# A change to a kernel

A Trainium2 kernel in raw Bass. Each change is traced through the code before it is run; then its result is given, and at the end why.

## The inputs

From the reference program:

~~~python
D_MODEL = 1024
BATCH = 1
SEQ = 512
DEPTH = 2
MIX_WIDTH = D_MODEL
MLA_HEADS = 8
MLA_NOPE_DIM = 64
MLA_ROPE_DIM = 32
MLA_V_DIM = 64
MLA_Q_LORA = 384
MLA_KV_LORA = 256
MLA_WIDTH = MLA_HEADS * MLA_V_DIM
ROPE_THETA = 10000.0
Q_BLOCK = 128
CONV_CH = MIX_WIDTH - MLA_WIDTH
CONV_GROUPS = 8
CONV_K = 31
IN_COLS = MLA_Q_LORA + MLA_KV_LORA + MLA_ROPE_DIM + 2 * CONV_CH
D_FF = 2816
FFN_CONV_K = 3
EPS = 1e-6
DEPTH_2 = 1
HEAD_DIM = 64
N_HEADS = D_MODEL // HEAD_DIM
NSA_HEADS = N_HEADS // 2
SWA_HEADS = N_HEADS - NSA_HEADS
NSA_KV = 2
NSA_GROUP = NSA_HEADS // NSA_KV
SWA_KV = 2
SWA_GROUP = SWA_HEADS // SWA_KV
MIX_WIDTH_2 = (NSA_HEADS + SWA_HEADS) * HEAD_DIM
SWA_WINDOW = 128
NSA_WINDOW = 512
CMP_LEN = 32
CMP_STRIDE = 16
CMP_HIDDEN = 256
SLC_BLOCK = 64
SLC_TOPK = 16
NSA_BRANCHES = 3
BAND_QBLOCK = 128
SLC_QCHUNK = 64
CONV_WIDTH = 3
RMS_EPS = 1e-6
NEG = -1e30
BIG = 1e9
IN_WIDTH = int(sum(IN_SIZES))
IN_SPLITS = [int(v) for v in np.cumsum(IN_SIZES)[:-1]]
def setup_inputs(seed=0):
    out = dict(first_inputs(seed))
    for name, value in second_inputs(seed + 1).items():
        if name != "x":
            out[name + "_2"] = value
    return out
def setup_inputs(seed=0):
    import zlib
    import numpy as np
    out = dict(_drawn_inputs(seed))
    spreads = {}
    factors = {'g_mix': 5.745,
     'g_q': 8.0,
     'g_kv': 8.0,
     'g_conv_ln': 4.236,
     'b_conv_ln': 3.011,
     'g_ffn': 3.615,
     'b_dw_ffn': 2.997,
     'swa_sinks_2': 5.153,
     'conv_b_2': 3.495,
     'b_dw_conv': 3.233}
    for name, (base, spread) in spreads.items():
        noise = np.random.default_rng([zlib.crc32(name.encode()), seed]).standard_normal(out[name].shape)
        drawn = base * np.exp(spread * noise) if base else spread * noise
        out[name] = __import__('jax').numpy.asarray(drawn.astype(out[name].dtype))
    for name, factor in factors.items():
        out[name] = (out[name] * factor).astype(out[name].dtype)
    return out
~~~

## The kernel

This version passes the check below. Parts that the changes do not touch are left out, as marked.

~~~python
import concourse.bass as bass
from concourse import mybir
from contextlib import ExitStack, contextmanager
import numpy as np
P = 128
D, SEQ, DEPTH = 1024, 512, 2
KD = D // P
NT = SEQ // P
EPS = 1e-6
H, NOPE, ROPE, VD = 8, 64, 32, 64
HQ = NOPE + ROPE
QL, KVL = 384, 256
KQ, KKV = QL // P, KVL // P
# ... lines 14 to 18 left out
FF = 2816
KF = FF // P
RAW = 4
SPL = 2
SLAB = 1024
S_IN = 0
S_UQ = S_IN + 2 * KC + KQ + KKV + 1
S_UKV = S_UQ + H // 2
S_O = S_UKV + 2
S_UP = S_O + KD
S_DN = S_UP + 2 * KF
DN_K = (6, 6, 5, 5)
SLABS = S_DN + 4 * KD
GROUPS = SLABS // RAW
assert SLABS % RAW == 0 and sum(DN_K) == KF
Q_CQ = KQ
Q_CKV = Q_CQ + KKV
Q_MEAN = Q_CKV + KC - 2
# ... lines 37 to 44 stand in the diff
O_ORDER = (6, 7, 0, 1, 2, 3, 4, 5)
C_GMIX, C_GFFN, C_GQ, C_GKV, C_BCONV, C_GLN, C_BLN, C_BFFN, C_W0 = 0, 8, 16, 19, 21, 25, 29, 33, 77
C_CONV = 128
TAPS_ALONE = 8
def tap_order():
    left = {c: 0 for c in range(KC)}
    order = [(0, k) for k in range(TAPS_ALONE)]
    left[0] = TAPS_ALONE
    for c in range(1, KC):
        while left[c - 1] < TAPS:
            order += [(c - 1, left[c - 1]), (c, left[c])]
            left[c - 1], left[c] = left[c - 1] + 1, left[c] + 1
    return order + [(KC - 1, k) for k in range(left[KC - 1], TAPS)]
# ... lines 58 to 60 left out
LCOLS = 384
# ... lines 62 to 65 left out
C2_APRE, C2_APOST, C2_NSA, C2_SWA, C2_FPRE, C2_FPOST, C2_FIN, C2_BFFN = (
    C2, C2 + 8, C2 + 16, C2 + 20, C2 + 24, C2 + 32, C2 + 40, C2 + 48)
C2_W0, C2_W1, C2_W2, C2_PE = C2 + 128, C2 + 172, C2 + 256, C2 + 300
# ... lines 69 to 76 left out
JS = CL // 2
S2_O = S2_CMP + 2 * JS // 4
S2_UP = S2_O + KD
S2_DN = S2_UP + 2 * KF
G2 = DEPTH * GROUPS
SC_CMP, SC_SLC, SC_WIN, SC_SWA = range(4)
PAIRS = H2 // 2
# ... lines 84 to 100 left out
        self.sem, self.before, self.per = sem, before, per
    def at(self, layer, n):
        return layer * self.per + (n + self.before)
class Link:
    def __init__(self, eng, sem):
        self.eng, self.sem, self.base, self.n, self.total = eng, sem, 0, 0, 0
# ... lines 107 to 112 left out
    def loop(self, trips, per):
        outer, before = self.base + self.n, self.total
        with self.eng.Fori(0, trips) as i:
            self.base, self.n = i * per + outer, 0
            yield i
            assert self.total - before == per, (self.total - before, per)
        self.base, self.n, self.total = outer + trips * per, 0, before + trips * per
def build(nc, A, out):
# ... lines 121 to 123 left out
    with ctx:
# ... lines 125 to 130 left out
        h_hi = sb("h_hi", [P, KD, SEQ], f32r)
        h_lo = sb("h_lo", [P, KD, SEQ], f32r)
        raw = sb("raw", [P, RAW, SLAB])
        w_hi = sb("w_hi", [P, SPL, SLAB], f32r)
        w_lo = sb("w_lo", [P, SPL, SLAB], f32r)
        const = sb("const", [P, KCOLS])
        cols = sb("cols", [P, C2 + LCOLS])
# ... lines 138 to 141 left out
        ones = sb("ones", [P, P])
# ... lines 143 to 146 left out
        tz = sb("tz", [P, 4, SEQ])
        ssq = sb("ssq", [P, SEQ])
        sq = sb("sq", [P, SEQ])
        rstd = sb("rstd", [P, 2, SEQ])
        zr = sb("zr", [P, 2, SEQ])
# ... lines 152 to 165 left out
        def at(name, shape, off, dt=f32):
            n = int(np.prod(shape[1:])) * 4
            assert off + n <= ARENA, (name, off + n)
            return nc.alloc_sbuf_tensor_at(name, shape, dt, offset=A0 + off)
        KB = 1024
        x_in = at("x_in", [P, NT, D], 0)
        rows = at("rows", [P, 9, P], 16 * KB)
        pos_i = at("pos_i", [P, SEQ], 24 * KB, i32)
# ... lines 174 to 180 stand in the diff
        craw = at("craw", [P, KQ + KKV, SEQ], 0)
        c_hi = at("c_hi", [P, KQ + KKV, SEQ], 10 * KB, f32r)
# ... lines 183 to 185 left out
        qT = at("qT", [P, H, SEQ], 30 * KB)
        kT = at("kT", [P, H, SEQ], 46 * KB)
        vN = at("vN", [P, NT, H * VD], 62 * KB)
# ... lines 189 to 192 left out
        a_hi = at("a_hi", [P, KF, SEQ], 0, f32r)
# ... lines 194 to 209 left out
        hidc = at("hidc", [P, 2, CHID], 65 * KB)
        pr2 = at("pr2", [P, 3, 2, SEQ], 54 * KB)
# ... lines 212 to 218 stand in the diff
        w2k = at("w2k", [P, 2, 2 * HD2], 86 * KB)
        w2v = at("w2v", [P, 2, HD2], 87 * KB)
        mixg = nc.alloc_sbuf_tensor_at("mixg", [P, KD, SEQ], f32, offset=H_HI)
        x_out = nc.alloc_sbuf_tensor_at("x_out", [P, NT, D], f32, offset=H_HI + KD * SEQ * 4)
        bank = [ctx.enter_context(nc.psum_tensor(f"bank{i}", [P, SEQ], f32)) for i in range(8)]
        STAT = bank[7]
        VG_B = bank[4], bank[5], bank[1], bank[2]
# ... lines 226 to 231 stand in the diff
        raw_ready = [sem(f"raw_ready{i}") for i in range(RAW)]
        def tally(name, before=0, per=0):
            return Tally(sem(name), before, per)
        hi_ready = tally("hi_ready", 0, SLABS)
        lo_ready = tally("lo_ready", RAW, SLABS)
        slab_used = tally("slab_used", 0, SLABS)
        loaded = [sem(f"loaded{i}") for i in range(3)]
# ... lines 239 to 245 stand in the diff
        fixed = tally("fixed")
        fixed_p = tally("fixed_p")
        x_done = tally("x_done", KD, 2 * KD)
        ssq_done = tally("ssq_done", 1, Q_DN)
        sum_hi, sum_lo = tally("sum_hi", 0, 7), tally("sum_lo", 0, 7)
        stat_done = tally("stat_done", 0, 6)
        rstd_done = tally("rstd_done", 0, 5)
# ... lines 253 to 256 left out
        op_lo = tally("op_lo", KD, 2 * KD + KQ + KKV)
# ... lines 258 to 292 left out
        zr_done = tally("zr_done", 0, 2 * KF)
        z_done = tally("z_done", 4, 2 * KF)
# ... lines 295 to 308 left out
        vg_ready = [sem(f"vg_ready{i}") for i in range(RAW)]
# ... lines 310 to 312 left out
        kv_mm, kv_done = tally("kv_mm"), tally("kv_done")
        cs_mm, cs_sub, cs_exp = tally("cs_mm"), tally("cs_sub"), tally("cs_exp")
# ... lines 315 to 321 stand in the diff
        d_in, d_uq, d_ukv, d_o, d_up, d_dn = (kview(A[n]) for n in ("w_in", "w_uq", "w_ukv", "w_o", "w_up", "w_down"))
        d_in2, d_out2, d_up2, d_dn2 = (kview(A[n]) for n in ("w_in_2", "w_out_2", "w_up_2", "w_down_2"))
# ... lines 324 to 348 left out
        def parts(n0, k, n):
            return tuple(w[:, n0 % SPL, 0:k * n].rearrange("p (k n) -> p k n", k=k) for w in (w_hi, w_lo))
# ... lines 351 to 446 left out
        def _(pe):
            mm = nc.tensor.matmul
            def mm3(o, w, m, start, stop):
                (wh, wl), (mh, ml) = w, m
                mm(o, wh, mh, start=start, stop=False)
                mm(o, wh, ml, start=False, stop=False)
                return mm(o, wl, mh, start=False, stop=stop)
            def slab_ready(g, n0):
                pe.wait_ge(lo_ready.sem, g * RAW + (n0 + 1 + lo_ready.before))
            def sum_parts(L, n, of, slot, to=None, start=True, stop=True):
                pe.wait_ge(sum_lo.sem, sum_lo.at(L, n + 1))
                to = STAT if to is None else to
                mm(to[:, :], ones_r[:, :], of[:, slot, 0, :], start=start, stop=False)
                last = mm(to[:, :], ones_r[:, :], of[:, slot, 1, :], start=False, stop=stop)
                if stop:
                    last.then_inc(stat_done.sem, 1)
            def sums(L, n_ready, n_free):
                pe.wait_ge(ssq_done.sem, ssq_done.at(L, n_ready - 1))
                if n_free is not None:
                    pe.wait_ge(rstd_done.sem, rstd_done.at(L, n_free))
                mm(STAT[:, :], ones[:, :], ssq[:, :], start=True, stop=False)
                pe.wait_ge(ssq_done.sem, ssq_done.at(L, n_ready))
                mm(STAT[:, :], ones[:, :], sq[:, :], start=False, stop=True).then_inc(stat_done.sem, 1)
# ... lines 470 to 477 left out
            for c in range(KD):
                if c >= 4:
                    pe.wait_ge(x_done.sem, c - 3)
                for t in range(NT):
                    last = nc.tensor.transpose(bank[c % 4][:, t * P:(t + 1) * P], x_in[:, t, c * P:(c + 1) * P], eye)
                last.then_inc(setup_t.sem, 1)
            turn_rows(0)
# ... lines 485 to 493 stand in the diff
                        pe.wait_ge(op_lo.sem, op_lo.at(L, k0 + n + 1))
                    last = mm3(bank[s][:, :], (w[0][:, k, :], w[1][:, k, :]), (h_hi[:, k, :], h_lo[:, k, :]),
                               n == 0, n == KD - 1)
                last.then_inc(slab_used.sem, 1)
            def up(g, L, i, s0, order):
                for s in range(4):
                    up_slab(g, L, i, s, s0, order, None)
            def down(g, L, i, s0, xn, behind=None):
                for s in range(8):
                    m = s // 4
                    slab_ready(g, s0 + s)
                    if s % 4 == 0:
                        pe.wait_ge(x_done.sem, x_done.at(L, i * 2 + (xn + m - 1)))
# ... lines 507 to 512 left out
                    last.then_inc(slab_used.sem, 1)
# ... lines 514 to 762 left out
            def scores2(u):
                b, c, t = UNITS[u]
                q, k = {SC_SLC: (qn, "ks"), SC_WIN: (qn, "kw"), SC_SWA: (qx, "kx")}[b]
                k0, n = keys_of(b, t)
# ... lines 767 to 795 left out
            def values2(u):
                b, c, t = UNITS[u]
                k0, n = keys_of(b, t)
# ... lines 799 to 837 left out
            pe.wait_ge(op_lo.sem, op_lo.at(N, PAIRS))
            for m in range(KD):
# ... lines 840 to 843 left out
                if m == 7:
                    pe.wait_ge(rstd_done.sem, rstd_done.at(N, 4))
                last = out_part(m, 0, 0, PAIRS)
                if m % 2 == 1:
                    last.then_inc(slab_used.sem, 1)
                if m == 2:
                    pe.wait_ge(y_done.sem, y_done.at(N, 8))
                    pe.wait_ge(rstd_done.sem, rstd_done.at(N, 3))
                    sum_parts(N, SUM_NSA, s_nsa, 0)
            for i, m in enumerate(O_ORDER):
                if i % 2 == 0:
                    slab_ready(G2, S2_O + 4 + i // 2)
                for k in range(PAIRS):
                    if i == 0:
# ... lines 858 to 896 stand in the diff
            def turn_x(n):
                t, b = divmod(n, 2)
# ... lines 899 to 903 left out
            pe.wait_ge(x_done.sem, x_done.at(N, 2 * KD))
            pe.wait_ge(zr_done.sem, zr_done.at(N, 2 * KF))
            down(G2 + KD - 2, N, KD // 2 - 1, S2_DN, 2 * KD, lambda s: turn_x(s))
# ... lines 907 to 910 left out
            def turn_ahead(t):
                for c in range(KD - 1):
                    last = turn_mix(t, c)
                    if c == 3:
# ... lines 915 to 921 stand in the diff
                tok = slice(t * P, (t + 1) * P)
                mm(STAT[:, t:t + 1], ssq[:, tok], ones[:, 0:1], start=True, stop=False)
                last = mm(STAT[:, t:t + 1], tz[:, 3, tok], ones[:, 0:1], start=False, stop=True)
# ... lines 925 to 935 left out
        def _(act):
            A_ = nc.scalar.activation
            link = Link(act, act_link)
# ... lines 939 to 952 stand in the diff
            def log_exp_table():
                nc.scalar.preload_act_table_set("natural_log_exp_and_others")
            def inv_root(L, n_stat, n, width, table=False, eps=True):
                if table:
                    log_exp_table()
                act.wait_ge(stat_done.sem, stat_done.at(L, n_stat))
                link(A_(rstd[:, n % 2, :], STAT[:, :], ACT.Ln, bias=epsc[:, :] if eps else 0.0, scale=1.0 / width))
                A_(rstd[:, n % 2, :], rstd[:, n % 2, :], ACT.Exp, scale=-0.5).then_inc(rstd_done.sem, 1)
            def sum_high(to, slot, src):
                A_(to[:, slot, 0, :], src, ACT.Copy).then_inc(sum_hi.sem, 1)
            def op_high(L, n, dst, c):
                act.wait_ge(op_f.sem, op_f.at(L, n + 1))
                A_(dst, tz[:, c % 4, :], ACT.Copy).then_inc(op_hi.sem, 1)
            def gain_high(L, n_x, m, gain):
                act.wait_ge(x_done.sem, x_done.at(L, n_x))
                A_(h_hi[:, m, :], x[:, m, :], ACT.Copy, scale=gain).then_inc(op_hi.sem, 1)
            def col_rows(b, n_turn):
                act.wait_ge(setup_t.sem, n_turn)
                A_(cols[:, b * LCOLS:(b + 1) * LCOLS], bank[4 + b][:, 0:LCOLS], ACT.Copy).then_inc(cols_done.sem, 1)
            log_exp_table()
            act.wait_ge(fixed.sem, 1)
            for t in range(NT):
# ... lines 975 to 977 left out
                A_(sq_in[:, :], x_in[:, t, :], ACT.Square, accum_out=r_in[:, t:t + 1]).then_inc(in_done.sem, 1)
            act.wait_ge(in_done.sem, NT)
            nc.scalar.preload_act_table(ACT.Sin)
# ... lines 981 to 985 left out
            for c in range(KD):
                if c == KD // 2:
                    split(0, 0, 0)
                act.wait_ge(x_done.sem, c + 1)
                A_(h_hi[:, c, :], x[:, c, :], ACT.Copy, scale=cols[:, C_GMIX + c:C_GMIX + c + 1]).then_inc(op_hi.sem, 1)
            split(0, 0, 1)
            A_(lc[:, :], cols[:, 0:LCOLS], ACT.Copy).then_inc(lc_done.sem, 1)
# ... lines 993 to 1004 stand in the diff
                        ch = i * 2 + (j + (s % 2) * KF)
                        A_(tz[:, s, :], zr[:, s % 2, :], ACT.Identity, bias=c_b(ch), scale=c_w1(ch)).then_inc(z1_done.sem, 1)
                    act.wait_ge(z_done.sem, z_done.at(L, i * 4 + (2 * j + 1)))
                    A_(tz[:, 2 * j, :], tz[:, 2 * j, :], fn).then_inc(g_done.sem, 1)
                    act.wait_ge(af_done.sem, af_done.at(L, i * 2 + (j + 1)))
                    A_(a_hi[:, bass.ds(i * 2 + j, 1), :], tz[:, 2 * j + 1:2 * j + 2, :], ACT.Copy).then_inc(ah_done.sem, 1)
            with link.loop(DEPTH, 5) as L:
                g = L * GROUPS
                for i, (kind, j) in enumerate(IN_ORDER):
                    if i == 0:
                        act.wait_ge(ssq_done.sem, ssq_done.at(L, 0))
                        sum_high(s_in, 0, ssq[:, :])
                    if i == 1:
                        act.wait_ge(stat_done.sem, stat_done.at(L, 1))
                        act.wait_ge(s2_done.sem, s2_done.at(L, 0))
                        link(A_(zr[:, 1, :], STAT[:, :], ACT.Ln, bias=epsc[:, :], scale=1.0 / D))
                        A_(zr[:, 0, :], zr[:, 1, :], ACT.Exp, scale=-0.5).then_inc(rstd_done.sem, 1)
                        A_(zr[:, 1, :], zr[:, 1, :], ACT.Exp, bias=lneb[:, :]).then_inc(ve_done.sem, 1)
                    if i == I_CQ:
                        act.wait_ge(ssq_done.sem, ssq_done.at(L, Q_CQ))
                        sum_high(s_in, 1, ssq[:, :])
                    if i == I_CKV:
                        act.wait_ge(ssq_done.sem, ssq_done.at(L, Q_CKV))
                        sum_high(s_in, 0, ssq[:, :])
                    split(L, g, S_IN + i + SPL)
                    if kind == "c":
                        act.wait_ge(slab_used.sem, g * RAW + (S_IN + i + 1))
                    if kind == "g":
                        act.wait_ge(gr_done.sem, gr_done.at(L, j + 1))
                        A_(tz[:, j % 2, :], tz[:, j % 2, :], ACT.Sigmoid).then_inc(sig_done.sem, 1)
# ... lines 1035 to 1141 left out
                for i, m in enumerate(O_ORDER):
# ... lines 1143 to 1147 left out
                    if i >= 4:
                        act.wait_ge(ssq_done.sem, ssq_done.at(L, Q_VAR + max(1, i - 4)))
                    A_(tz[:, i % 4, :], x[:, m, :], ACT.Square).then_inc(xs_done.sem, 1)
                act.wait_ge(ssq_done.sem, ssq_done.at(L, Q_O))
# ... lines 1152 to 1157 left out
                with act.Fori(0, KD // 2) as i:
                    for s in range(8):
                        split(L, g + i * 2, S_DN + s + SPL)
                        if s % 4 == 3:
                            m = s // 4
                            xm = x[:, bass.ds(i * 2 + m, 1), :]
                            act.wait_ge(x_done.sem, x_done.at(L, i * 2 + (KD + m + 1)))
                            A_(h_hi[:, bass.ds(i * 2 + m, 1), :], xm, ACT.Copy, scale=lc[:, bass.ds(i * 2 + (m + C_GNX), 1)])\
                                .then_inc(op_hi.sem, 1)
                            act.wait_ge(s2_done.sem, s2_done.at(L, i * 2 + (m - 1)))
                            A_(zr[:, m:m + 1, :], xm, ACT.Square, scale=cols[:, bass.ds(i * 2 + (m + C2_FIN), 1)]).then_inc(xf_done.sem, 1)
                act.wait_ge(gfa_done.sem, 1)
                act.wait_ge(op_lo.sem, op_lo.at(L, KQ + KKV + 2 * KD))
# ... lines 1171 to 1183 stand in the diff
            for i, (kind, j, _) in enumerate(T_ORDER):
                if i == 0:
                    act.wait_ge(ssq_done.sem, ssq_done.at(N, 0))
                    sum_high(s_two, 0, ssq[:, :])
                    act.wait_ge(s2_done.sem, s2_done.at(N, 0))
                    sum_high(s_two, 1, ssq2[:, :])
# ... lines 1190 to 1195 left out
                dst = vc_raw[:, :] if kind == "vc" else tz[:, (i - 1) % 2, :]
                A_(dst, bank[i % 4][:, :], ACT.Copy, scale=sc).then_inc(rc_done.sem, 1)
# ... lines 1198 to 1201 left out
                if i == 1:
                    act.wait_ge(m2_done.sem, 1)
                    link(A_(zr[:, 1, :], zr[:, 0, :], ACT.Ln, bias=epsc[:, :], scale=1.0 / D))
                    A_(zr[:, 1, :], zr[:, 1, :], ACT.Exp, scale=-0.5).then_inc(rstd_done.sem, 1)
                if i == 6:
                    act.wait_ge(rcol_mm.sem, 1)
                    A_(r_in[:, :], bank[6][:, 0:NT], ACT.Copy).then_inc(rcol_done.sem, 1)
                    A_(r_neg[:, :], bank[6][:, 0:NT], ACT.Copy, scale=-1.0).then_inc(rcol_done.sem, 1)
                if i in (8, 11):
                    t = i // 11
                    act.wait_ge(xe_f.sem, t + 1)
                    A_(xe_hi[:, t, :, :], xe[:, t, :, :], ACT.Copy).then_inc(xe_h.sem, 1)
# ... lines 1214 to 1220 left out
            for t in range(NT):
                A_(gates[:, t * NG:(t + 1) * NG], VG_B[t][:, 2 * P:2 * P + NG], ACT.Exp,
                   scale=r_neg[:, t:t + 1]).then_inc(gate_exp.sem, 1)
# ... lines 1224 to 1239 left out
            for s in range(len(UNITS) + 2):
# ... lines 1241 to 1251 left out
                if s == 1:
                    for n in range(2 * NT):
                        e, t = divmod(n, NT)
                        act.wait_ge(ct_mm.sem, n + 1)
                        A_(ct_all[0:NC, :, t, e, :], CT_B[n % 2][0:NC, :].rearrange("p (c n) -> p c n", c=PAIRS),
                           ACT.Copy).then_inc(ct_done.sem, 1)
                if s >= 2:
# ... lines 1259 to 1263 left out
                    for j in range(0, n, 2):
# ... lines 1265 to 1267 left out
                        A_(pt2[:, u % 2, 2 * j:2 * j + w, :], bank[4 + hv % 2][:, 0:w * P].rearrange("p (k n) -> p k n", n=P),
                           ACT.Copy).then_inc(pt_done.sem, 1)
                if s == U_MID + 6:
                    inv_root(N, 3, 0, H2 * HD2)
                if 0 <= s - (U_MID + 7) < PAIRS:
                    c = s - (U_MID + 7)
                    op_high(N, c, h_hi[:, PAIRS + c, :], c)
            split(N, G2, S2_O + SPL)
            act.wait_ge(ssq_done.sem, ssq_done.at(N, 2 * (PAIRS + 1)))
            sum_high(s_nsa, 0, ssq[:, :])
            inv_root(N, 4, 1, H2 * HD2)
            for c in range(PAIRS):
                if c == 2:
                    split(N, G2, S2_O + 1 + SPL)
                op_high(N, PAIRS + c, h_hi[:, c, :], c % 2)
            for n in range(2, 4):
                split(N, G2, S2_O + n + SPL)
            for i, m in enumerate(O_ORDER):
# ... lines 1286 to 1305 stand in the diff
            with act.Fori(0, KD // 2 - 1) as i:
                for s in range(8):
                    split(N, i * 2 + G2, S2_DN + s + SPL)
            for s in range(8):
                if s < 8 - SPL:
                    split(N, G2 + KD - 2, S2_DN + s + SPL)
                act.wait_ge(xt_t.sem, s + 1)
                A_(x_out[:, s // 2, s % 2 * SEQ:(s % 2 + 1) * SEQ], bank[s % 4][:, :], ACT.Copy).then_inc(xt_done.sem, 1)
            log_exp_table()
            act.wait_ge(x_done.sem, x_done.at(N, 3 * KD))
            A_(tz[:, 3, :], zr[:, 1, :], ACT.Square).then_inc(last_sq.sem, 1)
            act.wait_ge(col_stat.sem, 1)
            link(A_(r_in[:, :], STAT[:, 0:NT], ACT.Ln, bias=epsc[:, :], scale=1.0 / D))
            A_(r_in[:, :], r_in[:, :], ACT.Exp, scale=-0.5).then_inc(col_root.sem, 1)
        @block.vector
        def _(dve):
# ... lines 1322 to 1325 left out
            def split(g, n0):
                dve.wait_ge(hi_ready.sem, g * RAW + (n0 + 1))
                for dst, src in split_aps(g, n0):
                    last = v.tensor_tensor(dst(w_lo), src(raw), dst(w_hi).bitcast(f32), ALU.subtract)
                last.then_inc(lo_ready.sem, 1)
# ... lines 1331 to 1343 left out
            def sum_low(L, n, to, slot, src):
                dve.wait_ge(sum_hi.sem, sum_hi.at(L, n + 1))
                v.tensor_tensor(to[:, slot, 1, :], src, to[:, slot, 0, :].bitcast(f32), ALU.subtract).then_inc(sum_lo.sem, 1)
# ... lines 1347 to 1377 left out
            for c in range(KD):
                dve.wait_ge(setup_t.sem, c + 1)
                v.tensor_copy(x[:, c, :], bank[c % 4][:, :]).then_inc(x_done.sem, 1)
            def low_in(c):
                dve.wait_ge(op_hi.sem, c + 1)
                v.scalar_tensor_tensor(h_lo[:, c, :], x[:, c, :], cols[:, C_GMIX + c:C_GMIX + c + 1], h_hi[:, c, :].bitcast(f32),
                                       ALU.mult, ALU.subtract).then_inc(op_lo.sem, 1)
# ... lines 1385 to 1390 left out
            v.tensor_tensor(ssq[:, :].rearrange("p (t n) -> p t n", t=NT), eye.rearrange("p (o n) -> p o n", o=1).to_broadcast([P, NT, P]),
                            r_in[:, :].rearrange("p (t o) -> p t o", o=1).to_broadcast([P, NT, P]), ALU.mult).then_inc(ssq_done.sem, 1)
            split(0, 1)
            dve.wait_ge(trig_sin.sem, 1)
            link(v.tensor_scalar(trig[:, :], trig[:, :], const[:, K_SIGN:K_SIGN + 1], None, ALU.mult))
# ... lines 1396 to 1409 stand in the diff
                            a, b = max(0, -sh), SEQ - max(0, sh)
                            ins = v.scalar_tensor_tensor(tz[:, s, a:b], zr[:, s % 2, a + sh:b + sh], tap(n, ch), tz[:, s, a:b],
                                                         ALU.mult, ALU.add)
                            if n == 0:
                                link(ins)
                            else:
                                ins.then_inc(z_done.sem, 1)
                    dve.wait_ge(g_done.sem, g_done.at(L, i * 2 + (j + 1)))
                    dve.wait_ge(z_done.sem, z_done.at(L, i * 4 + (2 * j + 2)))
                    v.tensor_tensor(tz[:, 2 * j + 1, :], tz[:, 2 * j, :], tz[:, 2 * j + 1, :], ALU.mult).then_inc(af_done.sem, 1)
                    dve.wait_ge(ah_done.sem, ah_done.at(L, i * 2 + (j + 1)))
                    v.tensor_tensor(a_lo[:, bass.ds(i * 2 + j, 1), :], tz[:, 2 * j + 1:2 * j + 2, :],
                                    a_hi[:, bass.ds(i * 2 + j, 1), :].bitcast(f32), ALU.subtract).then_inc(al_done.sem, 1)
            def down2(g, i, splits):
                for s in range(8):
                    if s < splits:
                        split(g, S2_DN + s + SPL)
# ... lines 1427 to 1433 stand in the diff
                        v.tensor_scalar(dst, zr[:, m, :], cols[:, bass.ds(i * 2 + (m + C2_FPOST), 1)], None, ALU.mult)\
                            .then_inc(mixg_done.sem, 1)
            with link.loop(DEPTH, 2 + KC + H // 2 + 2 * KF) as L:
# ... lines 1437 to 1441 left out
                def conv(n, upto=KC * TAPS):
                    for idx in range(taps[0], min(taps[0] + n, upto)):
# ... lines 1444 to 1449 left out
                        else:
                            dve.wait_ge(tap_done.sem, tap_done.at(L, TAP_ORDER.index((c, k - 1)) + 1))
# ... lines 1452 to 1707 left out
            for s in range(len(UNITS) + 4):
# ... lines 1709 to 1736 left out
                if 0 <= c <= PAIRS:
                    if c == 0:
                        dve.wait_ge(rstd_done.sem, rstd_done.at(N, 3))
# ... lines 1740 to 1743 left out
            split(G2, S2_O + SPL)
            sum_low(N, SUM_NSA, s_nsa, 0, ssq[:, :])
            dve.wait_ge(rstd_done.sem, rstd_done.at(N, 4))
            for c0 in (0, 2):
                dve.wait_ge(op_lo.sem, op_lo.at(N, PAIRS + c0))
                op_gen(N, PAIRS + c0, 2, yn[:, c0:c0 + 2, :], lambda c: cols[:, C2_NSA + c0 + c:C2_NSA + c0 + c + 1],
# ... lines 1750 to 1775 stand in the diff
            dve.wait_ge(col_root.sem, 1)
            for t in range(NT):
                for b in range(2):
                    dve.wait_ge(out_t.sem, OUT_T[t][b])
                    o = x_out[:, t, b * SEQ:(b + 1) * SEQ]
                    v.scalar_tensor_tensor(o, bank[OUT_B[t][b]][:, :], r_in[:, t:t + 1], o, ALU.mult, ALU.add).then_inc(out_c.sem, 1)
        @block.gpsimd
        def _(pool):
# ... lines 1784 to 1786 left out
            def first(a, b, op):
                p.tensor_tensor(ssq[:, :], a, b, op).then_inc(ssq_done.sem, 1)
            def add(a, n):
                pool.wait_ge(ssq_done.sem, n)
                p.tensor_tensor(ssq[:, :], ssq[:, :], a, ALU.add).then_inc(ssq_done.sem, 1)
            def square(chunk, n):
                pool.wait_ge(ssq_done.sem, n)
                link(p.tensor_tensor(sq[:, :], chunk, chunk, ALU.mult))
                p.tensor_tensor(ssq[:, :], ssq[:, :], sq[:, :], ALU.add).then_inc(ssq_done.sem, 1)
            def square_last(chunk, n):
                pool.wait_ge(ssq_done.sem, n)
                p.tensor_tensor(sq[:, :], chunk, chunk, ALU.mult).then_inc(ssq_done.sem, 1)
            def zero(L, stat):
                pool.wait_ge(stat_done.sem, stat_done.at(L, stat))
                one = ones[:, 0:1].to_broadcast([P, SEQ])
                first(one, one, ALU.subtract)
            def squares(L, n0, count, chunk, ready, stat, whole):
                zero(L, stat)
                for c in range(count):
                    ready(c)
                    (square if whole or c < count - 1 else square_last)(chunk(c), ssq_done.at(L, n0 + c))
# ... lines 1808 to 1811 left out
            def squares_down(L, chunk, stat, n0, nx, last):
                if last:
                    one = ones[:, 0:1].to_broadcast([P, SEQ])
                    link(p.tensor_tensor(ssq2[:, :], one, one, ALU.subtract))
                zero(L, stat)
                with link.loop(KD // 2 - 1, 2) as i:
                    for m in range(2):
                        pool.wait_ge(x_done.sem, x_done.at(L, i * 2 + (nx + m + 1)))
                        square(chunk(i, m), ssq_done.at(L, i * 2 + (n0 + m)))
                        if last:
                            scaled(L, i, m)
                for c in range(KD - 2, KD - (not last)):
                    pool.wait_ge(x_done.sem, x_done.at(L, nx + c + 1))
                    square(chunk(KD // 2 - 1, c % 2), ssq_done.at(L, n0 + c))
                    if last:
                        scaled(L, KD // 2 - 1, c % 2)
            pool.wait_ge(fixed.sem, 1)
            with link.loop(DEPTH, KD + 1) as L:
# ... lines 1830 to 1843 left out
                def whole(c):
                    pool.wait_ge(tap_done.sem, tap_done.at(L, TAP_ORDER.index((c, TAPS - 1)) + 1))
                pool.wait_ge(stat_done.sem, stat_done.at(L, 3))
# ... lines 1847 to 1852 left out
                pool.wait_ge(stat_done.sem, stat_done.at(L, 4))
                pool.wait_ge(cenq_done.sem, cenq_done.at(L, 2))
                first(tz[:, 0, :], tz[:, 1, :], ALU.add)
                for c in range(2, KC):
                    pool.wait_ge(cenq_done.sem, cenq_done.at(L, c + 1))
                    add(tz[:, c, :], ssq_done.at(L, Q_MEAN + c - 1))
                pool.wait_ge(stat_done.sem, stat_done.at(L, 5))
                pool.wait_ge(xs_done.sem, xs_done.at(L, 2))
                first(tz[:, 0, :], tz[:, 1, :], ALU.add)
                for c in range(2, KD):
                    pool.wait_ge(xs_done.sem, xs_done.at(L, c + 1))
                    add(tz[:, c % 4, :], ssq_done.at(L, Q_VAR + c - 1))
                squares_down(L, lambda i, m: x[:, bass.ds(i * 2 + m, 1), :].rearrange("p a n -> p (a n)"), 6, Q_O + 1, KD, True)
            N = DEPTH
# ... lines 1867 to 1875 stand in the diff
        "cmp_w2_2", "swa_sinks_2", "ffn_pre_norm_2", "ffn_post_norm_2", "w_up_2", "conv_w_2", "conv_b_2",
        "w_down_2"]
# ... lines 1878 to 1913 left out
~~~

## The check

Each version is built for the chip and then run in the instruction-level simulator with its race detector on. The run must end, and the outputs must be finite and agree with the reference within bounds. A version can fail by a data race, a semaphore race, a deadlock, NaN or inf, wrong values, a read of memory that it has not written, or a refusal by the build. The simulator fills memory that was never written with NaN and refuses most reads of bytes that still belong to an earlier tile. The race detector takes semaphore waits and drains, with what follows from them, as order. Queue order serves between TensorE's matmuls and transposes, except in the row-tile case below; on another engine it does not order a compute instruction's write after an earlier compute instruction's read, whatever the distance. It also counts as data races, when nothing orders them, two engines on one PSUM bank and 32-partition quadrant, reads included; two matmuls from different row tiles of one tiling mode into one bank and quadrant; and two Pool instructions in which different Q7 cores both read or both write the same 16 partitions, the cores being counted from each operand's start partition. A wait on an engine's compute instruction covers its earlier compute instructions. Most reads of SBUF or PSUM bytes last written under another tensor's name are refused, padding included.

## Change 1, to the kernel above

~~~diff
--- before.py
+++ after.py
@@ -37,8 +37,11 @@
 Q_VAR = Q_MEAN + KC - 1
 Q_O = Q_VAR + KD - 1
 Q_DN = Q_O + KD + 1
+Q2_MIX = 2 * (H // 2 + 1) + KD - 2
+Q2_PRE = Q2_MIX + KD - 1
+Q2_DN = Q2_PRE + 1
 SUM_IN, SUM_CQ, SUM_CKV, SUM_MEAN, SUM_LAST, SUM_VAR, SUM_FFN = range(7)
-SUM_FIN, SUM_NSA = 1, 2
+SUM_FIN, SUM_NSA, SUM_MIX, SUM_PRE = 1, 2, 3, 4
 IN_ORDER = [("a", 0), ("g", 0), ("a", 1), ("g", 1), ("c", 0), ("c", 1), ("c", 2), ("c", 3), ("c", 4),
             ("a", 2), ("g", 2), ("a", 3), ("g", 3), ("r", 0)]
 I_CQ, I_CKV = 7, 9
@@ -174,7 +177,9 @@
         ang = at("ang", [P, SEQ], 26 * KB)
         turns = at("turns", [P, SEQ], 28 * KB)
         sq_in = at("sq_in", [P, D], 30 * KB)
-        xsq = at("xsq", [P, 4, SEQ], 54 * KB)
+        xsq = at("xsq", [P, KD, SEQ], 54 * KB)
+        w_first = at("w_first", [P, 3, 2, SLAB], 16 * KB, f32r)
+        s_mix = at("s_mix", [P, 2, 2, SEQ], 70 * KB, f32r)
         csq = at("csq", [P, 4, SEQ], 54 * KB)
         s_in = at("s_in", [P, 2, 2, SEQ], 30 * KB, f32r)
         s_at = at("s_at", [P, 2, 2, SEQ], 12 * KB, f32r)
@@ -212,7 +217,6 @@
         pt2 = at("pt2", [P, 2, 2 * NT, P], 66 * KB)
         cs = at("cs", [P, 2, NT * PAIRS, NC], 28 * KB)
         mixp = at("mixp", [P, KD, SEQ], 0)
-        mix = at("mix", [P, KD, SEQ], 68 * KB)
         hid = at("hid", [P, 4, 2 * NC], 84 * KB)
         kcT = at("kcT", [P, 2 * NC], 85 * KB)
         vcn = at("vcn", [P, KV2 * HD2], 85 * KB + 512)
@@ -226,6 +230,7 @@
         C_B, CT_B = (bank[4], bank[5]), (bank[6], bank[7])
         S2_B = ((bank[0], bank[1]), (bank[2], bank[3]))
         S_B, T_B, O_B = ((bank[4], bank[5]), (bank[2], bank[7])), (bank[6], bank[0]), (bank[1], bank[3])
+        FIRST_B, FIRST_ENDS = (4, 5, 6, 3), (3, 0, 1, 2)
         OUT_B = ((0, 1), (2, 3), (4, 6), (0, 1))
         OUT_T = ((1, 4), (2, 5), (3, 6), (7, 8))
         UQ_B, K_B, V_B = ((0, 1), (2, 3), (4, 5), (0, 6)), (4, 2), (0, 1, 3, 6)
@@ -239,7 +244,7 @@
         x_loaded = [sem(f"x_loaded{t}") for t in range(NT)]
         rows_ready = [sem(f"rows_ready{i}") for i in range(DEPTH + 1)]
         in_done, mixsq_done = tally("in_done"), tally("mixsq_done")
-        xsq_done, xsq_used = tally("xsq_done"), tally("xsq_used")
+        xsq_done = tally("xsq_done")
         setup_t = tally("setup_t")
         cols_done = tally("cols_done")
         trig_arg, trig_sin, trig_done = tally("trig_arg"), tally("trig_sin"), tally("trig_done")
@@ -315,7 +320,7 @@
         ct_mm, ct_done = tally("ct_mm"), tally("ct_done")
         coef_done, o2_even = tally("coef_done"), tally("o2_even")
         op2 = tally("op2")
-        mix_done, mixp_done = tally("mix_done"), tally("mixp_done")
+        mixp_done = tally("mixp_done")
         act_link, dve_link, pool_link = sem("act_link"), sem("dve_link"), sem("pool_link")
         def kview(ap):
             return ap.rearrange("l (k p) n -> p (l k) n", p=P)
@@ -485,9 +490,10 @@
             pe.wait_ge(fixed.sem, 1)
             for b in range(1, DEPTH + 1):
                 turn_rows(b)
-            def up_slab(g, L, i, s, s0, order, k0, between=None):
+            def up_slab(g, L, i, s, s0, order, k0, between=None, free=False):
                 slab_ready(g, s0 + s)
-                pe.wait_ge(z_done.sem, z_done.at(L, i * 4 + (s - 3)))
+                if not free:
+                    pe.wait_ge(z_done.sem, z_done.at(L, i * 4 + (s - 3)))
                 w = parts(s0 + s, KD, P)
                 for n, k in enumerate(order):
                     if k0 is not None:
@@ -858,39 +864,34 @@
                         pe.wait_ge(op_lo.sem, op_lo.at(N, PAIRS + k + 1))
                     last = out_part(m, 1, k, k + 1)
                 last.then_inc(o2_even.sem if i % 2 == 0 else slab_used.sem, 1)
-            n_mix = 2 * (PAIRS + 1) + KD - 1
-            pe.wait_ge(ssq_done.sem, ssq_done.at(N, n_mix - 1))
             pe.wait_ge(rstd_done.sem, rstd_done.at(N, 4))
-            mm(STAT[:, :], ones[:, :], ssq[:, :], start=True, stop=False)
-            pe.wait_ge(ssq_done.sem, ssq_done.at(N, n_mix))
-            mm(STAT[:, :], ones[:, :], sq[:, :], start=False, stop=False)
-            for c in range(2):
-                pe.wait_ge(mixsq_done.sem, c + 1)
-                last = mm(STAT[:, :], ones[:, :], xsq[:, c, :], start=False, stop=c == 1)
-            last.then_inc(stat_done.sem, 1)
-            pe.wait_ge(rstd_done.sem, rstd_done.at(N, 5))
-            w = [parts(S2_UP + s, KD, P) for s in range(2)]
-            for s in range(2):
-                slab_ready(G2, S2_UP + s)
-                pe.wait_ge(z_done.sem, z_done.at(N, s - 3))
+            sum_parts(N, SUM_MIX, s_mix, 0, stop=False)
+            pe.wait_ge(mixsq_done.sem, KD)
+            mm(STAT[:, :], ones[:, :], xsq[:, KD - 1, :], start=False, stop=True).then_inc(stat_done.sem, 1)
             def up_chunk(s, k):
-                last = mm3(bank[s][:, :], (w[s][0][:, k, :], w[s][1][:, k, :]), (h_hi[:, k, :], h_lo[:, k, :]),
+                w = parts(S2_UP + s, KD, P) if s == 3 else [w_first[:, s, x, :].rearrange("p (k n) -> p k n", k=KD) for x in range(2)]
+                if k == 0:
+                    slab_ready(G2, S2_UP + s)
+                if s in (0, 3):
+                    pe.wait_ge(op_lo.sem, op_lo.at(N, KD + k + 1))
+                last = mm3(bank[FIRST_B[s]][:, :], (w[0][:, k, :], w[1][:, k, :]), (h_hi[:, k, :], h_lo[:, k, :]),
                            k == 0, k == KD - 1)
                 if k == KD - 1:
                     last.then_inc(slab_used.sem, 1)
-            for k in range(KD):
-                pe.wait_ge(xsq_done.sem, k + 1)
-                last = mm(STAT[:, :], ones[:, :], xsq[:, k % 4, :], start=k == 0, stop=k == KD - 1)
-                last.then_inc(xsq_used.sem if k < KD - 1 else stat_done.sem, 1)
-                pe.wait_ge(op_lo.sem, op_lo.at(N, KD + k + 1))
-                up_chunk(0, k)
-                if k >= 4:
-                    up_chunk(1, k - 4)
-            for k in range(KD - 4, KD):
-                up_chunk(1, k)
-            for s in range(2, 4):
-                up_slab(G2, N, 0, s, S2_UP, range(KD), None)
-            with pe.Fori(1, KF // 2) as i:
+            for k in range(KD - 2):
+                for s in range(4):
+                    up_chunk(s, k)
+            for s in FIRST_ENDS:
+                for k in range(KD - 2, KD):
+                    up_chunk(s, k)
+                if s == 1:
+                    pe.wait_ge(rstd_done.sem, rstd_done.at(N, 5))
+                    sum_parts(N, SUM_PRE, s_mix, 1)
+            for s in range(4):
+                if s == 3:
+                    pe.wait_ge(zr_done.sem, zr_done.at(N, 4))
+                up_slab(G2 + 1, N, 1, s, S2_UP, range(KD), None, free=True)
+            with pe.Fori(2, KF // 2) as i:
                 up(i + G2, N, i, S2_UP, range(KD))
             with pe.Fori(0, KD // 2 - 1) as i:
                 down(i * 2 + G2, N, i, S2_DN, 2 * KD)
@@ -915,7 +916,7 @@
                         last.then_inc(out_t.sem, 1)
             turn_ahead(0)
             turn_ahead(1)
-            pe.wait_ge(ssq_done.sem, ssq_done.at(N, 2 * (PAIRS + 1) + 2 * KD - 1))
+            pe.wait_ge(ssq_done.sem, ssq_done.at(N, Q2_DN + KD - 1))
             pe.wait_ge(rstd_done.sem, rstd_done.at(N, 6))
             pe.wait_ge(last_sq.sem, 1)
             for t in range(NT):
@@ -939,14 +940,14 @@
             act.wait_ge(fixed_p.sem, 1)
             for dst, src in ROWS[0]:
                 act.dma_start(dst, src).then_inc(rows_ready[0], 16)
-            def split(L, g, n0):
+            def split(L, g, n0, after=None):
                 act.wait_ge(raw_ready[n0 % RAW], (g + (n0 // RAW + 1)) * 16)
                 if isinstance(g, int) and g == G2 and S2_V <= n0 < S2_CMP:
                     act.wait_ge(vg_ready[n0 % RAW], 16 * (len(VG_COLS) - 1))
                 if not isinstance(g, int) and S_UKV <= n0 < S_O:
                     act.wait_ge(ukv_ready[n0 - S_UKV], (L + 1) * 16)
                 if n0 >= SPL:
-                    act.wait_ge(slab_used.sem, g * RAW + (n0 - SPL + 1))
+                    act.wait_ge(slab_used.sem, g * RAW + (n0 - SPL + 1 if after is None else after))
                 for dst, src in split_aps(g, n0):
                     last = A_(dst(w_hi), src(raw), ACT.Copy)
                 last.then_inc(hi_ready.sem, 1)
@@ -993,12 +994,11 @@
             col_rows(1, KD + 2)
             col_rows(2, KD + 3)
             act.wait_ge(cols_done.sem, 3)
-            def up(g, L, i, s0, c_w1, c_b, fn, table=None):
+            def up(g, L, i, s0, c_w1, c_b, fn, ahead=False):
                 for j in range(2):
                     for s in (2 * j, 2 * j + 1):
-                        split(L, g, s0 + s + SPL)
-                        if s == 0 and table is not None:
-                            nc.scalar.preload_act_table(table)
+                        if not ahead:
+                            split(L, g, s0 + s + SPL)
                         act.wait_ge(zr_done.sem, zr_done.at(L, i * 4 + (s + 1)))
                         if s == 2 * j:
                             act.wait_ge(al_done.sem, al_done.at(L, i * 2 + (j - 1)))
@@ -1171,13 +1171,10 @@
                 A_(lc[:, :], cols[:, bass.ds((L + 1) * LCOLS, LCOLS)], ACT.Copy).then_inc(lc_done.sem, 1)
                 log_exp_table()
             N = DEPTH
-            def squares_ring(nx, gains):
-                for c in range(KD):
-                    act.wait_ge(x_done.sem, x_done.at(N, nx + c + 1))
-                    if c >= 4:
-                        act.wait_ge(xsq_used.sem, c - 3)
-                    A_(xsq[:, c % 4, :], x[:, c, :], ACT.Square).then_inc(xsq_done.sem, 1)
-                    gain_high(N, nx + c + 1, c, cols[:, gains + c:gains + c + 1])
+            def split_first(s):
+                n0 = S2_UP + s
+                act.wait_ge(raw_ready[n0 % RAW], (G2 + (n0 // RAW + 1)) * 16)
+                A_(w_first[:, s, 0, :], raw[:, n0 % RAW, :], ACT.Copy).then_inc(hi_ready.sem, 1)
             def step2(n0):
                 split(N, G2, n0 + SPL)
                 act.wait_ge(slab_used.sem, G2 * RAW + n0 + 1)
@@ -1286,20 +1283,30 @@
                 if i % 2 == 0:
                     act.wait_ge(o2_even.sem, i // 2 + 1)
                 else:
-                    if i < KD - 1:
+                    if i < 5:
                         split(N, G2, S2_O + 4 + i // 2 + SPL)
                     act.wait_ge(slab_used.sem, G2 * RAW + S2_O + 4 + i // 2 + 1)
-                if i >= KD - 2:
-                    A_(xsq[:, i - (KD - 2), :], bank[m][:, :], ACT.Square).then_inc(mixsq_done.sem, 1)
-                A_(mix[:, m, :], bank[m][:, :], ACT.Copy).then_inc(mix_done.sem, 1)
-                act.wait_ge(mix_done.sem, i + 1)
-                A_(mixp[:, m, :], mix[:, m, :], ACT.Copy, scale=cols[:, C2_APOST + m:C2_APOST + m + 1]).then_inc(mixp_done.sem, 1)
-            split(N, G2, S2_O + KD - 1 + SPL)
+                A_(xsq[:, i, :], bank[m][:, :], ACT.Square).then_inc(mixsq_done.sem, 1)
+                A_(mixp[:, m, :], bank[m][:, :], ACT.Copy, scale=cols[:, C2_APOST + m:C2_APOST + m + 1]).then_inc(mixp_done.sem, 1)
+                if 3 <= i < 6:
+                    split_first(i - 3)
+                if i == 5:
+                    split(N, G2, S2_UP + 3, after=S2_O + 7)
+                if i == KD - 2:
+                    act.wait_ge(ssq_done.sem, ssq_done.at(N, Q2_MIX))
+                    sum_high(s_mix, 0, ssq[:, :])
             inv_root(N, 5, 0, D)
-            squares_ring(KD, C2_FPRE)
+            for c in range(KD):
+                gain_high(N, KD + c + 1, c, cols[:, C2_FPRE + c:C2_FPRE + c + 1])
+                A_(xsq[:, c, :], x[:, c, :], ACT.Square).then_inc(xsq_done.sem, 1)
+            split(N, G2, S2_UP + 4, after=S2_UP + 1)
+            split(N, G2, S2_UP + 5, after=S2_UP)
+            act.wait_ge(ssq_done.sem, ssq_done.at(N, Q2_PRE))
+            sum_high(s_mix, 1, ssq[:, :])
             inv_root(N, 6, 0, D)
+            nc.scalar.preload_act_table(ACT.Gelu_apprx_tanh)
             up(G2, N, 0, S2_UP, lambda ch: cols[:, ch + C2_W2:ch + C2_W2 + 1],
-               lambda ch: cols[:, ch + C2_BFFN:ch + C2_BFFN + 1], ACT.Gelu_apprx_tanh, ACT.Gelu_apprx_tanh)
+               lambda ch: cols[:, ch + C2_BFFN:ch + C2_BFFN + 1], ACT.Gelu_apprx_tanh, ahead=True)
             with act.Fori(1, KF // 2) as i:
                 up(i + G2, N, i, S2_UP, lambda ch: cols[:, bass.ds(ch + C2_W2, 1)],
                    lambda ch: cols[:, bass.ds(ch + C2_BFFN, 1)], ACT.Gelu_apprx_tanh)
@@ -1396,14 +1403,16 @@
             dve.wait_ge(cols_done.sem, 3)
             gn = cols[:, (DEPTH - 1) * LCOLS + C_GNX:(DEPTH - 1) * LCOLS + C_GNX + KD]
             v.tensor_tensor(gn, gn, cols[:, C2_FIN:C2_FIN + KD], ALU.mult).then_inc(gfa_done.sem, 1)
-            def up(g, L, i, s0, shifts, tap, n_root):
+            def up(g, L, i, s0, shifts, tap, n_root, first=False):
                 for j in range(2):
                     for s in (2 * j, 2 * j + 1):
-                        dve.wait_ge(slab_used.sem, g * RAW + (s0 + s + 1))
+                        dve.wait_ge(slab_used.sem, g * RAW + (s0 + (FIRST_ENDS.index(s) if first else s) + 1))
                         if s == 0:
                             dve.wait_ge(rstd_done.sem, rstd_done.at(L, n_root))
-                        v.tensor_tensor(zr[:, s % 2, :], bank[s][:, :], rstd[:, 0, :], ALU.mult).then_inc(zr_done.sem, 1)
-                        split(g, s0 + s + SPL)
+                        b = bank[FIRST_B[s] if first else s]
+                        v.tensor_tensor(zr[:, s % 2, :], b[:, :], rstd[:, 0, :], ALU.mult).then_inc(zr_done.sem, 1)
+                        if not first:
+                            split(g, s0 + s + SPL)
                         dve.wait_ge(z1_done.sem, z1_done.at(L, i * 4 + (s + 1)))
                         ch = i * 2 + (j + (s % 2) * KF)
                         for n, sh in enumerate(shifts):
@@ -1427,7 +1436,7 @@
                     if s % 4 == 3:
                         m = s // 4
                         dve.wait_ge(slab_used.sem, g * RAW + (S2_DN + s + 1))
-                        dve.wait_ge(ssq_done.sem, ssq_done.at(N, i * 2 + (2 * (PAIRS + 1) + KD - 1 + m)))
+                        dve.wait_ge(ssq_done.sem, ssq_done.at(N, i * 2 + (Q2_DN - 1 + m)))
                         v.tensor_copy(zr[:, m, :], bank[4 + m][:, :]).then_inc(x_done.sem, 1)
                         dst = mixg[:, bass.ds(i * 2 + m, 1), :].rearrange("p a n -> p (a n)")
                         dve.wait_ge(x_done.sem, x_done.at(N, i * 2 + (2 * KD + m + 1)))
@@ -1750,26 +1759,37 @@
                        lambda c: 1, h_hi[:, c0:c0 + 2, :], h_lo[:, c0:c0 + 2, :])
                 if c0 == 0:
                     split(G2, S2_O + 1 + SPL)
-            for n in range(2, KD):
+            for n in range(2, 6):
                 split(G2, S2_O + n + SPL)
+            for s in range(3):
+                n0 = S2_UP + s
+                dve.wait_ge(hi_ready.sem, G2 * RAW + n0 + 1)
+                v.tensor_tensor(w_first[:, s, 1, :], raw[:, n0 % RAW, :], w_first[:, s, 0, :].bitcast(f32), ALU.subtract)\
+                    .then_inc(lo_ready.sem, 1)
+            split(G2, S2_UP + 3)
+            sum_low(N, SUM_MIX, s_mix, 0, ssq[:, :])
             dve.wait_ge(rstd_done.sem, rstd_done.at(N, 5))
             dve.wait_ge(mixp_done.sem, KD)
-            for i in range(KD + 2):
+            for i in range(KD + 1):
                 if i < KD:
                     if i >= 2:
                         dve.wait_ge(x_done.sem, x_done.at(N, KD + i - 1))
                     v.tensor_tensor(tz[:, i % 2, :], mixp[:, i, :], rstd[:, 0, :], ALU.mult).then_inc(op2.sem, 1)
-                    op2.before += 1
-                if 1 <= i <= KD:
-                    dve.wait_ge(op2.sem, op2.before - (i < KD))
-                    v.tensor_tensor(x[:, i - 1, :], x[:, i - 1, :], tz[:, (i - 1) % 2, :], ALU.add).then_inc(x_done.sem, 1)
-                if i >= 2:
-                    c = i - 2
+                    dve.wait_ge(op2.sem, i + 1)
+                    v.tensor_tensor(x[:, i, :], x[:, i, :], tz[:, i % 2, :], ALU.add).then_inc(x_done.sem, 1)
+                if i >= 1:
+                    c = i - 1
                     dve.wait_ge(op_hi.sem, op_hi.at(N, KD + c + 1))
                     v.scalar_tensor_tensor(h_lo[:, c, :], x[:, c, :], cols[:, C2_FPRE + c:C2_FPRE + c + 1], h_hi[:, c, :].bitcast(f32),
                                            ALU.mult, ALU.subtract).then_inc(op_lo.sem, 1)
-            with link.loop(KF // 2, 4) as i:
-                up(i + G2, N, i, S2_UP, (-2, -1), lambda n, ch: cols[:, bass.ds(ch + (C2_W0, C2_W1)[n], 1)], 6)
+            split(G2, S2_UP + 4)
+            sum_low(N, SUM_PRE, s_mix, 1, ssq[:, :])
+            split(G2, S2_UP + 5)
+            def tap2(n, ch):
+                return cols[:, bass.ds(ch + (C2_W0, C2_W1)[n], 1)]
+            up(G2, N, 0, S2_UP, (-2, -1), tap2, 6, first=True)
+            with link.loop(KF // 2 - 1, 4) as i:
+                up(i + (G2 + 1), N, i + 1, S2_UP, (-2, -1), tap2, 6)
             with dve.Fori(0, KD // 2 - 1) as i:
                 down2(i * 2 + G2, i, 8)
             down2(G2 + KD - 2, KD // 2 - 1, 8 - SPL)
@@ -1867,9 +1887,16 @@
             squares(N, 1, PAIRS, lambda c: yw[:, c, :], lambda c: pool.wait_ge(y_done.sem, y_done.at(N, 2 + c + 1)), 2, False)
             squares(N, PAIRS + 2, PAIRS, lambda c: yn[:, c, :],
                     lambda c: pool.wait_ge(y_done.sem, y_done.at(N, c + 1 if c < 2 else 4 + c + 1)), 3, True)
-            n_mix = 2 * (PAIRS + 1)
-            squares(N, n_mix + 1, KD - 2, lambda c: mix[:, O_ORDER[c], :], lambda c: pool.wait_ge(mix_done.sem, c + 1), 4, False)
-            squares_down(N, lambda i, m: zr[:, m, :], 5, n_mix + KD, 2 * KD, False)
+            def sums_of(done, n0, count, stat):
+                pool.wait_ge(stat_done.sem, stat_done.at(N, stat))
+                pool.wait_ge(done.sem, 2)
+                first(xsq[:, 0, :], xsq[:, 1, :], ALU.add)
+                for c in range(2, count):
+                    pool.wait_ge(done.sem, c + 1)
+                    add(xsq[:, c, :], ssq_done.at(N, n0 + c - 1))
+            sums_of(mixsq_done, 2 * (PAIRS + 1), KD - 1, 4)
+            sums_of(xsq_done, Q2_MIX, KD, 5)
+            squares_down(N, lambda i, m: zr[:, m, :], 6, Q2_DN, 2 * KD, False)
 _INS = ["x", "positions", "g_mix", "w_in", "g_q", "w_uq", "g_kv", "w_ukv", "w_dw_conv", "b_dw_conv", "g_conv_ln",
         "b_conv_ln", "w_o", "g_ffn", "w_up", "w_dw_ffn", "b_dw_ffn", "w_down", "g_final", "w_in_2", "w_out_2",
         "attn_pre_norm_2", "attn_post_norm_2", "nsa_out_norm_2", "swa_out_norm_2", "cmp_pos_2", "cmp_w1_2",
~~~

### Trace

1. Hunks in order.
- Constants: `Q2_MIX`=16, `Q2_PRE`=23, `Q2_DN`=24 (H=8, KD=8); `SUM_MIX`=3, `SUM_PRE`=4.
- Arena: `xsq` grows to 54–70 KB, `w_first` is new at 16–40 KB, `s_mix` at 70–78 KB; `mix` is removed.
- Banks: `FIRST_B` (4,5,6,3), `FIRST_ENDS` (3,0,1,2). `xsq_used` and `mix_done` go.
- PE: `up_slab` gains `free`; the mix and pre-norm sums use high/low parts; the first four up slabs interleave, three from `w_first`, the fourth from `w_hi`/`w_lo`; final `ssq_done` wait renumbered.
- ACT: `split` gains `after`; `squares_ring` becomes `split_first`; output-projection loop, gain loop and first `up` rewritten.
- DVE: `up` gains `first`; down index, splits and residual loop changed.
- Pool: `sums_of` replaces the mix squares; `squares_down` waits stat 6.

2. Pool counts at N, as `ssq_done.at` arguments. The first `squares` zeroes to 1 and ends at 5; the second zeroes to 6 and ends at 10. `sums_of(mixsq_done, 10, 7, 4)`: `first` gives 11, c=2 waits 11 and gives 12, c=6 waits 15 and gives 16 = `Q2_MIX`. The second starts from 16: `first` gives 17, c=7 gives 23 = `Q2_PRE`. `squares_down` zeroes to 24, six loop squares reach 30, and c=6 gives 31 = `Q2_DN + KD - 1`. The counts agree.

3. Can `ssq` be rewritten while it is being split? Pool's second `first` waits stat 5, which PE raises after `sum_parts(N, SUM_MIX, ...)`, whose `sum_lo` wait follows both reads of `ssq`. For `squares_down`, stat 6 does the same for `SUM_PRE`. Ln's reads of STAT are protected by the `rstd_done` 4 and 5 waits. With `stop=False` no increment is made, so stat 5 comes only from the matmul on `xsq[:, KD - 1, :]`.

4. Is `xsq` reused too early? ACT rewrites it after `inv_root(N, 5, 0, D)`, which waits stat 5. That matmul reads slot 7 itself, and its chain covers Pool's reads of slots 0 to 6. Ordered.

5. First-group banks. PE waits only `mixsq_done` 8, while the `mixp` copy of bank 5 comes later on ACT. Does PE overwrite bank 5 first? `up_chunk(0, 0)` precedes `up_chunk(1, 0)` and waits `op_lo`, which DVE raises after `dve.wait_ge(mixp_done.sem, KD)`. That closes banks 4, 5, 6 and 3.

6. Weight slots. `parts` takes slot `n0 % SPL` with SPL=2, and S2_UP = S2_O + 8. Slab S2_UP+3 is S2_O+11, so it shares a slot with S2_O+5, S2_O+7 and S2_O+9. S2_UP+1 (= S2_O+9) now goes to `w_first`, so the last occupant before S2_UP+3 is S2_O+7.

7. ACT's output loop by hand.
- i=1: `split(N, G2, S2_O + 4 + i // 2 + SPL)` is S2_O+6, then the wait is for slab_used S2_O+5.
- i=3: the split is S2_O+7, which waits S2_O+6 (slab 5 used); then `split_first(0)`.
- i=4: `split_first(1)`.
- i=5: no old-style split; the wait is `S2_O + 4 + 2 + 1` = S2_O+7; then `split_first(2)`, then `split(N, G2, S2_UP + 3, after=S2_O + 7)`.

All counts carry the base G2*RAW.

8. Is S2_O+7 finished at that point? In PE's loop, `slab_ready(G2, S2_O + 4 + i // 2)` at i=6 asks for S2_O+7, and trips 6 and 7 multiply from it. Its release is `slab_used` at i=7, which brings the count to S2_O+8. The increment at i=5 brings it to S2_O+7, meaning slabs 0 to 6 are used. So `after=S2_O + 7` is met by the end of slab 6, just when PE is about to start on slab 7. Slab 7's last use needs S2_O+8.

9. Does another line order it? ACT's wait at i=5 is on the same count. `raw_ready` concerns the DMA into `raw`. `split_first` waits only on `raw_ready`. ACT's wait for `o2_even` 4, at i=6, comes after the split in ACT's queue. Nothing printed makes the ACT write into `w_hi` follow PE's trips 6 and 7, nor DVE's read of `w_hi` in `split(G2, S2_O + 5 + SPL)`. That read has no wait on the path of slab 6. PE's own `slab_ready` for S2_O+7 is no guard either: its `lo_ready` threshold can be met before the overwrite. The Trainium skill's overview page says engines run in parallel and order only through semaphores, so ACT's copies and PE's weight reads are unordered on the same bytes.

10. The low half. DVE's `split(G2, S2_UP + 3)` writes the same slot of `w_lo` after `hi_ready` for S2_UP+3, with no `slab_used` wait of its own in the printed `split`. It inherits only the S2_O+7 wait, so `w_lo` of slab 7 is exposed in the same way.

11. The later `after` values. For S2_UP+4, `after=S2_UP + 1` needs one first-group end, which is slab 3 since `FIRST_ENDS` starts with 3. S2_UP+5 takes slab 3's slot with `after=S2_UP`, which alone would be short. ACT has already waited S2_UP+1 on the line before, so this pair holds.

12. The second group. PE's free trips write banks 0 to 3; banks 0, 1 and 2 were not in `FIRST_B`, and bank 3 is guarded by `zr_done` 4. DVE's `FIRST_ENDS.index(s)` gives 1, 2, 3, 0 for s=0..3, matching the end order. Slab S2_UP+6 is split in `up` i=1 after slab_used S2_UP+5, which PE supplies from i=1, s=0. No cycle appears.

13. Does `dve.wait_ge(op2.sem, i + 1)` count from zero? It holds only if no left-out line raises `op2` earlier. Those lines are not printed, so nothing is concluded.

14. Weighing. Counters, banks and `xsq` reuse close. The early overwrite of slab S2_O+7's slot does not: the threshold is one short, and the write is unordered with PE's reads on every schedule. Wrong values could follow from the same overwrite, but the race detector should meet the unordered access first. The forecast is a data race on `w_hi` (with `w_lo` likewise) around the last output-projection slab.

Verdict before the run: it fails with a data race (chance of passing: 6 in 100).

### Result

The version failed with a data race.

~~~text
RaceCondition: Single-core race (core 0)
WRITE(w_hi) without proper synchronization with prior op READ(w_hi) which is PE instruction #6541, but this WRITE is only synchronized with PE instructions through #6539.
Prior Instruction I-4366 :  PE Matmult out=[dt.float32@bank4_set:[[512, 128], [1, 512]]] in=[dt.float32r@h_lo_set:[[4096, 128], [1, 512]], dt.float32r@w_hi_set:[[2048, 128], [1, 128]]] start_tensor_calc=False stop_tensor_calc=False tile_size=(128, 128) tile_position=(0, 0) 
Current Instruction I-6989 : ACT Activation wait:S[slab_used]>=240 out=[dt.float32r@w_hi_set:[[2048, 128], [1, 1024]]] in=[dt.float32@raw_set:[[4096, 128], [1, 1024]], 0, 1, 0] func=ActivationFunctionType.Copy  update:S[hi_ready]++1
~~~

## Trying a fix

Steps 8 and 9 found this fault. The ACT write that waits for `slab_used` 240 is `split(N, G2, S2_UP + 3, after=S2_O + 7)`; the PE read #6541, into `bank4`, is trip 6 of `O_ORDER`, on slab S2_O+7. The release is missing: S2_O+8, which ACT already awaits at i=7.

~~~diff
--- before.py
+++ after.py
@@ -1291,6 +1291,6 @@
                 if 3 <= i < 6:
                     split_first(i - 3)
-                if i == 5:
-                    split(N, G2, S2_UP + 3, after=S2_O + 7)
+                if i == KD - 1:
+                    split(N, G2, S2_UP + 3, after=S2_O + 8)
                 if i == KD - 2:
                     act.wait_ge(ssq_done.sem, ssq_done.at(N, Q2_MIX))
~~~

At i=7 the count S2_O+8 follows both trips on the last output slab, so ACT's write to `w_hi` is ordered, and DVE's write to `w_lo` inherits that through `hi_ready`. The order of the increments stays the same. PE's trips 6 and 7 need nothing from the moved split, so no cycle appears. The remaining risk is a hidden second fault, in the reused arena bytes or in the `op2` count, whose earlier users, if any, are left out. Chance of passing: 77 in 100.

The patched version passed the check.

The run confirms that the missing release was the fault: the check passes with ACT's split of S2_UP+3 at i=7, behind slab S2_O+7's last matmul; the patched version was not run on a chip. It cures the fault. It gives up that split's overlap with trips 6 and 7, which the slot does not allow, and puts it behind the `Q2_MIX` wait at i=6, which the slot does not need. `after=S2_O + 8` repeats a count that ACT awaits just before.

## Why change 1 failed

A ring slot may be overwritten only after the release of its last occupant. `parts` gives slot `n0 % SPL`, and, where slabs are released in order, as the output slabs are, `slab_used` (less the base g*RAW) reaches n0+1 when slab n0 is finished. Before the change, the default `n0 - SPL + 1` waited for the slot's previous slab.

The hazard exists on a chip too: the Trainium skill's overview page says engines synchronise only through semaphores and calls unsynced access a real hazard. Whether PE would read wrong weights there was not run.

The trace in hindsight. The forecast was right, and by the real cause. Steps 6 and 8 decide the case and hold; the message shows the PE read that step 9 named. Step 9's second victim, DVE's read of `w_hi`, rests on left-out loader lines: that instruction also reads `raw`, in the slot that S2_UP+3 refills, so `raw_ready` likely orders it. Step 10's `w_lo` exposure follows from printed lines, though the message does not report it; the repair removes it too, since DVE's split waits for ACT's later `hi_ready`. Step 13 left the `op2` wait open over left-out lines; it stands unchanged in the patched version, so the check does not object.

To carry over. When a change overrides a ring's default release count or routes some slabs around the ring, work out by slot parity which slab last held the slot, and check that the count includes that slab's own release.
